# A change to a kernel

A Trainium2 kernel in Tile. Each change is traced through the code before it is run; then its result is given, and at the end why.

## The inputs

From the reference program:

~~~python
D_MODEL = 1024
BATCH = 1
SEQ = 512
DEPTH = 1
ATTN_HEADS = 8
ATTN_KV_HEADS = 2
ATTN_GROUP = ATTN_HEADS // ATTN_KV_HEADS
HEAD_DIM = 64
WINDOW = 128
BLOCK = 128
NUM_BUCKETS = 32
MAX_DISTANCE = 128
GLA_HEADS = 4
GLA_KEY_DIM = D_MODEL // 2
GLA_VAL_DIM = D_MODEL
GLA_HEAD_K = GLA_KEY_DIM // GLA_HEADS
GLA_HEAD_V = GLA_VAL_DIM // GLA_HEADS
GLA_GATE_RANK = 16
GLA_GATE_TAU = 16.0
GLA_CHUNK = 64
D_FF = -(-8 * D_MODEL // (3 * 256)) * 256
PLE_DIM = 256
EPS = 1e-6
SPLITS = (ATTN_HEADS * HEAD_DIM, ATTN_KV_HEADS * HEAD_DIM, ATTN_KV_HEADS * HEAD_DIM,
          GLA_KEY_DIM, GLA_KEY_DIM, GLA_VAL_DIM, GLA_GATE_RANK, GLA_VAL_DIM,
          D_MODEL, D_MODEL)
D_IN = (ATTN_HEADS * HEAD_DIM + 2 * ATTN_KV_HEADS * HEAD_DIM + 2 * GLA_KEY_DIM
        + 2 * GLA_VAL_DIM + GLA_GATE_RANK + 2 * D_MODEL)
kernel_name = "hybrid_swa_gla_gated_merge"
_first_inputs = setup_inputs
_narrow_inputs = setup_inputs
~~~

The reference program's inputs, by name, type and shape:

~~~text
x: float32 [1, 512, 1024]
p: float32 [1, 1, 512, 256]
w_in: float32 [1, 1024, 5904]
w_gk2: float32 [1, 16, 512]
b_gk: float32 [1, 512]
sinks: float32 [1, 8]
rel_table: float32 [32, 8]
w_proj_attn: float32 [1, 512, 1024]
w_proj_gla: float32 [1, 1024, 1024]
gla_norm: float32 [1, 256]
w_out: float32 [1, 1024, 1024]
norm_mix: float32 [1, 1024]
norm_ffn: float32 [1, 1024]
w_ffn_in: float32 [1, 1024, 5632]
w_ffn_out: float32 [1, 2816, 1024]
norm_ple: float32 [1, 1024]
w_ple_gate: float32 [1, 1024, 1024]
w_ple: float32 [1, 256, 1024]
norm_final: float32 [1024]
~~~

## The kernel

This version passes the check below. Parts that the changes do not touch are left out, as marked.

~~~python
from contextlib import ExitStack, nullcontext
from itertools import chain
import concourse.bass as bass
import concourse.tile as tile
from concourse import mybir
from concourse.masks import make_identity
from concourse._compat import with_exitstack
F32 = mybir.dt.float32
F32R = mybir.dt.float32r
U8 = mybir.dt.uint8
AF = mybir.ActivationFunctionType
ALU = mybir.AluOpType
AX = mybir.AxisListType
P = 128
S = 512
D = 1024
NT = S // P
KD = D // P
EPS = 1e-6
# ... lines 20 to 22 left out
C_QA, C_KA, C_VA = 0, 512, 640
# ... lines 24 to 53 left out
):
# ... lines 55 to 61 left out
    norm_mix, norm_ffn, norm_ple = norm_mix[0], norm_ffn[0], norm_ple[0]
    cpool = ctx.enter_context(tc.tile_pool(name="cpool", bufs=1))
    big = ctx.enter_context(tc.tile_pool(name="big", bufs=16))
    wp = ctx.enter_context(tc.tile_pool(name="wp", bufs=4))
    tp = ctx.enter_context(tc.tile_pool(name="tp", bufs=8))
    sm = ctx.enter_context(tc.tile_pool(name="sm", bufs=4))
    psum = ctx.enter_context(tc.tile_pool(name="psum", bufs=8, space=bass.MemoryType.PSUM))
    dram = ctx.enter_context(tc.tile_pool(name="dram", bufs=1, space=bass.MemoryType.DRAM))
    ALL = slice(None)
    def tok(t):
        return slice(t * P, (t + 1) * P)
    def a8(name, shape=(P, 4, S), dt=F32):
        return big.tile(list(shape), dt, tag="a8", name=name)
    def t2(name, shape=(P, 512), dt=F32):
        return tp.tile(list(shape), dt, tag="t2", name=name)
    def bank(name):
        return psum.tile([P, 512], F32, tag="ps", name=name)
    class Split:
        def __init__(self, name, n=KD):
            self.hi = [a8(f"{name}_h{i}", dt=F32R) for i in range(-(-n // 4))]
            self.lo = [a8(f"{name}_l{i}", dt=F32R) for i in range(-(-n // 4))]
        def part(self, i, *at):
            return self.hi[i][(ALL,) + at], self.lo[i][(ALL,) + at]
        def rows(self, k):
            return self.part(k // 4, k % 4, ALL)
        def tile(self, k, t):
            return self.part(k // 4, k % 4, tok(t))
    def split(dst, src, scale=None, eng=nc.vector):
        hi, lo = dst
        if scale is None:
            nc.scalar.copy(hi, src)
            eng.tensor_tensor(out=lo, in0=src, in1=hi.bitcast(F32), op=ALU.subtract)
        else:
            nc.scalar.activation(hi, src, AF.Copy, scale=scale)
            nc.vector.scalar_tensor_tensor(
                out=lo, in0=src, scalar=scale, in1=hi.bitcast(F32), op0=ALU.mult, op1=ALU.subtract
            )
    def mm3(ps, l, r, first, last):
        nc.tensor.matmul(ps, lhsT=l[0], rhs=r[0], start=first, stop=False)
        nc.tensor.matmul(ps, lhsT=l[0], rhs=r[1], start=False, stop=False)
        nc.tensor.matmul(ps, lhsT=l[1], rhs=r[0], start=False, stop=last)
# ... lines 103 to 108 left out
    wfo = w_ffn_out.rearrange("(k p) c -> p k c", p=P)
    wpgt = w_ple_gate.rearrange("(k p) c -> p k c", p=P)
    units = []
    def u_cols(name, mat, c0):
        for kh in range(2):
            units.append((f"{name}{kh}", (4, 256), [((ALL,), mat[:, 4 * kh : 4 * kh + 4, c0 : c0 + 256])]))
    def u_quad(name, mat, c0):
        units.append((name, None, [[((ALL,), mat[:, 4 * kh : 4 * kh + 4, c0 : c0 + 256])] for kh in range(2)]))
    def u_tok_quads(name, mat, c0):
        for u in range(4):
            units.append((f"{name}{u}", "toks", [mat.rearrange("p (two k) c -> p k two c", two=2)[:, u, :, c0 : c0 + 512]]))
    def u_row_quads(name, mat, k0, n, c0):
        for u in range(n // 2):
            units.append((f"{name}{u}", "rows", [mat[:, k0 + 2 * u : k0 + 2 * u + 2, c0 : c0 + 512]]))
    def u_rows(name, mat, k0, n, c0, ncol=512, per=2):
        for u in range(n // per):
            k = k0 + per * u
            units.append((f"{name}{u}", (per, ncol), [((ALL,), mat[:, k : k + per, c0 : c0 + ncol])]))
    for u in range(4):
        ks = slice(2 * u, 2 * u + 2)
        units.append(
            (
                f"v0{u}",
                (2, 400),
                [
                    ((ALL, ALL, slice(0, 128)), wk[:, ks, C_VA : C_VA + 128]),
                    ((ALL, ALL, slice(128, 400)), wk[:, ks, C_VG + 768 : C_VG + 1040]),
# ... lines 136 to 138 left out
    u_rows("v2", wk, 0, KD, C_VG + 512, 256, 4)
    units.append(("ka", (KD, 128), [((ALL,), wk[:, :, C_KA : C_KA + 128])]))
    u_tok_quads("v1", wk, C_VG)
    for i in range(2):
        halves = []
        for kh in range(2):
            halves.append([])
            for e in range(2):
                for g in range(2):
                    c0 = C_QA + (4 * g + 2 * i + e) * 64
                    dst = (ALL, ALL, slice(128 * e + 64 * g, 128 * e + 64 * g + 64))
                    halves[-1].append((dst, wk[:, 4 * kh : 4 * kh + 4, c0 : c0 + 64]))
        units.append((f"qa{i}", None, halves))
# ... lines 152 to 155 left out
    for i in range(4):
        u_cols(f"ga{i}", wk, C_GA + 256 * i)
        units.append(
            (
                f"pa{i}",
                (4, 256),
                [((slice(64 * g, 64 * g + 64),), wpa[g][:, :, 256 * i : 256 * i + 256]) for g in range(2)],
            )
        )
    for i in range(4):
        u_quad(f"gg{i}", wk, C_GG + 256 * i)
    for i in range(4):
        units.append((f"pg{i}", None, [[((ALL,), wpg[:, kh, :, 256 * i : 256 * i + 256])] for kh in range(2)]))
    for i in range(2):
        u_rows(f"wo{i}", wo, 0, KD, 512 * i)
    for i in range(2):
        u_rows(f"pl{i}", wpl, 0, 2, 512 * i)
    FFN = ((0, 8), (8, 8), (16, 6))
    for gi, (f0, nf) in enumerate(FFN):
        for i in range(nf // 2):
# ... lines 176 to 185 stand in the diff
        def __init__(self):
            self.raw, self.sums, self.ready = [], {}, []
            self.pos = 0
            self.after = None
            self.loads, self.parts = [], []
            for name, shape, pieces in units:
                first = len(self.loads)
                if shape is None:
                    self.loads += [(f"{name}r{kh}", (4, 256), src) for kh, src in enumerate(pieces)]
                    self.parts += [(f"{name}.{j}", ("cols", j), first) for j in range(4)]
                elif shape in ("rows", "toks"):
                    self.loads.append((f"{name}r", (2, 512), [((ALL,), pieces[0])]))
                    self.parts += [(f"{name}.{j}", (shape, j), first) for j in range(2)]
                else:
                    self.loads.append((f"{name}r", shape, pieces))
                    self.parts.append((name, ("all", 0), first))
        def load_to(self, i):
            while len(self.raw) <= min(i, len(self.loads) - 1):
                name, (kt, ncol), pieces = self.loads[len(self.raw)]
                t = wp.tile([P, kt, ncol], F32, tag="raw", name=name, bufs=self.RAW)
                for dst, src in pieces:
                    self.dma = nc.sync.dma_start(t[dst], src)
                self.raw.append(t)
        def sums_to(self, i):
            for name, (kind, j), r in self.parts[: i + 1]:
                if kind == "all" or j or r in self.sums:
                    continue
                def sub(out, a, b, op=ALU.subtract):
                    with tc.issue_after(self.after) if self.after else nullcontext():
                        nc.gpsimd.tensor_tensor(out=out, in0=a, in1=b, op=op)
                if kind == "cols":
                    self.load_to(r + 1)
                    w0, w1 = self.raw[r : r + 2]
                    a11, a21, a12, a22 = w0[:, :, 0:P], w0[:, :, P:], w1[:, :, 0:P], w1[:, :, P:]
                    self.sums[r] = st = [wp.tile([P, 2, 4, P], F32, tag="ws", name=f"{name}s{i}", bufs=2) for i in range(2)]
                    sub(st[0][:, 0], a21, a22, ALU.add)
                    sub(st[0][:, 1], st[0][:, 0], a11)
                    sub(st[1][:, 0], a12, st[0][:, 1])
                    sub(st[1][:, 1], a11, a21)
# ... lines 225 to 230 stand in the diff
                        sub(st[0][:, 0], a21, a22, ALU.add)
                        sub(st[0][:, 1], st[0][:, 0], a11)
                        sub(st[1][:, 0], a12, st[0][:, 1])
                        sub(st[1][:, 1], a11, a21)
                        continue
# ... lines 236 to 241 stand in the diff
                name, (kind, j), r = self.parts[n]
                self.load_to(r + 1 if kind == "cols" else r)
# ... lines 244 to 250 stand in the diff
                    if j == 0 and kind == "toks":
                        split(at(slice(0, 2)), self.raw[r][:, :, 0:256])
                        split(at(2), self.raw[r][:, 1, 256:512])
                    elif j == 0:
                        split(at(0), self.raw[r][:, 0, 0:256])
                        split(at(slice(1, 3)), self.raw[r][:, 1].rearrange("p (a b) -> p a b", a=2))
                    else:
                        for k in range(2):
                            split(at(slice(2 * k, 2 * k + 2)), self.sums[r][k])
                elif j == 0:
                    for kh in range(2):
                        split(at(kh), self.raw[r + kh][:, :, 0:P], eng=nc.gpsimd if kh and name[:2] in self.POOL else nc.vector)
                elif j == 3:
                    split(at(0), self.raw[r + 1][:, :, P:], eng=nc.gpsimd if name[:2] in self.POOL else nc.vector)
                else:
                    self.sums_to(n)
                    split(w, self.sums[r][j - 1])
                self.ready.append(w)
# ... lines 269 to 277 left out
    def aside(dst, src):
        with tc.issue_after(W.dma.ins):
            nc.sync.dma_start(dst, src)
    ident = cpool.tile([P, P], F32, name="ident")
    make_identity(nc, ident)
    ones = cpool.tile([P, 1], F32, name="ones")
    nc.gpsimd.memset(ones, 1.0)
    mhalf = cpool.tile([P, 1], F32, name="mhalf")
    nc.gpsimd.memset(mhalf, -0.5)
    orow = t2("orow", (1, P))
    nc.gpsimd.memset(orow, 1.0)
    junk = cpool.tile([P, 512], mybir.dt.bfloat16, name="junk")
    def gain_tile(dst, g):
        nc.gpsimd.dma_start(dst, g.rearrange("(o d) -> o d", o=1).broadcast_to([P, D]))
        return [(dst, ALL)]
    def rsqrt(a, name):
        r = sm.tile([P, 1], F32, tag="rstd", name=name)
        return r, nc.gpsimd.tensor_tensor(out=r, in0=a, in1=mhalf, op=ALU.pow)
    def mean_eps(ss, n, name, eps=EPS):
        r = sm.tile([P, 1], F32, tag="ms", name=name)
        nc.vector.tensor_scalar(out=r, in0=ss, scalar1=1.0 / n, scalar2=eps, op0=ALU.mult, op1=ALU.add)
        return r
    def add_mean(ss, n, rest, name):
        r = sm.tile([P, 1], F32, tag="ms2", name=name)
        nc.vector.scalar_tensor_tensor(out=r, in0=ss, scalar=1.0 / n, in1=rest, op0=ALU.mult, op1=ALU.add)
        return r
    def norm_a(src, gain, xn, name):
        s2 = sm.tile([P, 2], F32, tag="s2", name=name)
        for i in range(2):
            nc.scalar.activation(junk, src[:, i * 512 : (i + 1) * 512], AF.Square, accum_out=s2[:, i : i + 1])
        m = add_mean(s2[:, 1:2], D, mean_eps(s2[:, 0:1], D, name + "m"), name + "n")
        r, ins = rsqrt(m, name + "r")
        for g, cs in gain:
            nc.vector.scalar_tensor_tensor(out=xn[:, cs], in0=src[:, cs], scalar=r, in1=g, op0=ALU.mult, op1=ALU.mult)
        return ins
    def norm_b(xn, hT, tt, name):
        for half in range(2):
            ps = bank(f"{name}t{half}")
            for j in range(4):
                k = half * 4 + j
                nc.tensor.transpose(out=ps[:, tok(j)], in_=xn[:, tok(k)], identity=ident)
            split(hT.part(half, ALL, tok(tt)), ps.rearrange("p (j t) -> p j t", j=4))
    x0 = [a8(f"x0_{i}", (P, 2, D)) for i in range(2)]
    xn = a8("xn0", (P, 2, D))
    gmix = []
    grow = a8("grow", (1, D))
    nc.sync.dma_start(grow, norm_mix.rearrange("(o d) -> o d", o=1))
    for i in range(2):
        nc.sync.dma_start(x0[0][:, 0, i * 512 : (i + 1) * 512], x[tok(0), i * 512 : (i + 1) * 512])
    W.load_to(1)
    for t in range(1, NT):
        nc.sync.dma_start(x0[t // 2][:, t % 2, :], x[tok(t), :])
    for i in range(2):
        ps = bank(f"gm{i}")
        nc.tensor.matmul(ps, lhsT=orow, rhs=grow[:, i * 512 : (i + 1) * 512], start=True, stop=True)
        gmix.append((ps, slice(i * 512, (i + 1) * 512)))
    class HQuads(Split):
        def sums(self):
            raw = [a8(f"hr{kh}") for kh in range(2)]
            for h in (slice(0, 256), slice(256, 512)):
                for r, hi, lo in zip(raw, self.hi, self.lo):
                    nc.gpsimd.tensor_tensor(
                        out=r[:, :, h], in0=hi[:, :, h].bitcast(F32), in1=lo[:, :, h].bitcast(F32), op=ALU.add
                    )
            sub = lambda o, x, y: nc.vector.tensor_tensor(out=o, in0=x, in1=y, op=ALU.subtract)
            (r11, r12), (r21, r22) = ((r[:, :, 0:256], r[:, :, 256:512]) for r in raw)
            self.t = {x: a8(f"h_{x}", (P, 2, 4, 256), F32R) for x in ("t1", "t2", "t3", "t4")}
            for x, o, a, b in (("t1", r11, r12, r11), ("t3", r12, r22, r12), ("t2", r22, r22, r11), ("t4", r21, r22, r21)):
                sub(o, a, b)
                split((self.t[x][:, 0], self.t[x][:, 1]), o)
        def spill(self):
            self.kept = dram.tile([4, P, 2048], F32, name="h_t")
            for i, t in enumerate(self.t.values()):
                aside(self.kept[i], t.bitcast(F32).rearrange("p a k t -> p (a k t)"))
        def restore(self):
            for i, x in enumerate(self.t):
                t = a8(f"h_{x}b", (P, 2, 4, 256))
                aside(t.rearrange("p a k t -> p (a k t)"), self.kept[i])
                self.t[x] = t.bitcast(F32R)
        def q(self, x):
            if x[0] == "t":
                return self.t[x][:, 0], self.t[x][:, 1]
            return self.part(int(x[1]) - 1, ALL, slice(256 * (int(x[2]) - 1), 256 * int(x[2])))
        def at(self, x, u, ts):
            hi, lo = self.q(x)
            return hi[:, u, ts], lo[:, u, ts]
    hT = HQuads("h")
    kv = a8("kv", (P, 2, 512))
# ... lines 366 to 371 stand in the diff
    def n0b(t):
        norm_b(xn[:, t % 2, :], hT, t, f"n0_{t}")
    def tok_mms(ps, w, lhs, t, k0, nk, ncol, first, last):
        for k in range(nk):
            mm3(
                ps[:, :ncol],
                lhs.tile(k0 + k, t),
                (w[0][:, k, :], w[1][:, k, :]),
                first and k == 0,
                last and k == nk - 1,
            )
    def v0_evac(t, ps):
        nc.scalar.copy(v_a[:, t, :], ps[:, 0:128])
        nc.vector.tensor_copy(v_g[1][:, t, 256:512], ps[:, 128:384])
# ... lines 386 to 392 left out
    for t in range(NT):
        ps = bank(f"v0ps{t}")
        for u in range(4):
            if t == 0:
                us.append(W.take(f"v0{u}", 0))
            tok_mms(ps, us[u], hT, t, 2 * u, 2, 400, u == 0, u == 3)
# ... lines 399 to 403 left out
                W.split_to(W.pos + u - 1)
        v0_evac(t, ps)
    hT.sums()
    bgk = cpool.tile([P, 4], F32, name="bgk")
    glag = cpool.tile([P, 2], F32, name="glag")
    sink = cpool.tile([P, 8], F32, name="sink")
    rt = cpool.tile([32, 8], F32, name="rt")
    oh = t2("oh")
    band = t2("band")
    w2 = t2("w2")
    mraw = a8("mraw", (P, 8, P))
    nc.sync.dma_start(rt, rel_table)
    nc.sync.dma_start(oh[0:32, 0:NB], c_onehot)
    nc.sync.dma_start(band[0:8, 0:NB], c_band)
# ... lines 418 to 423 stand in the diff
    nc.vector.tensor_copy(masks, mraw)
    def tok_inner(name, lhs, k0, nk, ncol, evac, per=2):
        nu = nk // per
        pss = [bank(f"{name}ps{t}") for t in range(NT)]
        for u in range(nu):
            w = W.take(f"{name}{u}")
            for t in range(NT):
                tok_mms(pss[t], w, lhs, t, k0 + per * u, per, ncol, u == 0, u == nu - 1)
                if u == nu - 1:
                    evac(t, pss[t])
                if t % 2:
                    yield
    def tok_outer(name, lhs, k0, nk, ncol, evac, per=2, order=(0, 1, 2, 3)):
        nu = nk // per
        ws = [W.take(f"{name}{u}", 0) for u in range(nu)]
        for t in order:
            ps = bank(f"{name}ps{t}")
            for u in range(nu):
                tok_mms(ps, ws[u], lhs, t, k0 + per * u, per, ncol, u == 0, u == nu - 1)
                if u == nu - 1:
                    evac(t, ps)
                if t == order[-1]:
                    W.split_to(W.pos + u)
                if u % 2:
                    yield
    def fm_mms(ps, w, cols, rhs, k0, nk, first, last):
        for k in range(nk):
            mm3(ps, (w[0][:, k, cols], w[1][:, k, cols]), rhs.rows(k0 + k), first and k == 0, last and k == nk - 1)
    def fm_pair(name, rhs, evac):
        pss = [bank(f"{name}ps{e}") for e in range(2)]
        for kh in range(2):
            w = W.take(f"{name}{kh}")
            for e in range(2):
                fm_mms(pss[e], w, tok(e), rhs, 4 * kh, 4, kh == 0, kh == 1)
                if kh:
                    evac(e, pss[e])
                yield
    def quad_pair(name, act, c, evac):
        px, py, pz, pv = (bank(f"{name}p{x}") for x in "xyzv")
        H = (slice(0, 256), slice(256, 512))
# ... lines 464 to 467 left out
        def add(out, a, b, op=ALU.add):
            nc.vector.tensor_tensor(out=out, in0=a, in1=b, op=op)
        u2, u43 = t2(f"{name}u2"), t2(f"{name}u43")
# ... lines 471 to 473 left out
        nc.scalar.copy(p1, px[:, H[0]])
        product(py[:, H[0]], w, 1, "b21")
        add(c[0][:, H[0]], py[:, H[0]], p1)
# ... lines 477 to 479 left out
        product(pv[:, H[0]], w, 1, "t2")
        add(u2[:, H[0]], pv[:, H[0]], p1)
# ... lines 482 to 485 left out
        add(
            u43.rearrange("p (a b) -> p a b", a=2),
            pz.rearrange("p (a b) -> p a b", a=2),
            u2[:, H[0]].unsqueeze(1).broadcast_to([P, 2, 256]),
        )
        add(c[0][:, H[1]], px[:, H[1]], u43[:, H[0]])
        evac(0)
        add(c[1][:, H[1]], pz[:, H[0]], u43[:, H[1]])
# ... lines 494 to 496 left out
        add(c[1][:, H[0]], u43[:, H[1]], py[:, H[1]], ALU.subtract)
        evac(1)
        yield
    ROWS = (
        (("p1", "a11", 0), ("p2", "a12", 1), ("p3", "s4", 2)),
        (("p5", "s1", 0), ("p7", "s3", 1), ("p6", "s2", 2), ("p4", "a22", 3)),
    )
    TOKS = (
        (("p1", "b11", 0), ("p2", "b21", 1), ("p4", "t4", 2)),
        (("p5", "t1", 0), ("p6", "t2", 1), ("p3", "b22", 2), ("p7", "t3", 3)),
    )
    def quad_rows(name, act, n, evac, plan=ROWS):
        nu = n // 2
        ps = {f"p{i}": bank(f"{name}p{i}").rearrange("p (t c) -> p t c", t=2) for i in (1, 2, 3, 5, 7, 6, 4)}
        for u in range(nu):
            for j in range(2):
                w = W.take(f"{name}{u}.{j}")
                for p_, x, b in plan[j]:
                    for t in range(2):
                        mm3(
                            ps[p_][:, t],
                            act.at(x, u, tok(t)),
                            (w[0][:, b], w[1][:, b]),
                            u == 0 and t == 0,
                            u == nu - 1 and t == 1,
                        )
                yield
        add = lambda o, a, b, op=ALU.add: nc.vector.tensor_tensor(out=o, in0=a, in1=b, op=op)
        if plan is ROWS:
            d = [t2(f"{name}d{i}", (P, 2, 256)) for i in range(4)]
        else:
            d = [evac(1, 1), evac(0, 0), evac(0, 1), evac(1, 0)]
            evac = lambda *_: None
        nc.scalar.copy(d[0], ps["p1"])
        add(d[1], ps["p2"], d[0])
        evac(0, 0, d[1])
        add(d[0], ps["p6"], d[0])
        add(d[2], ps["p5"], d[0])
        add(d[2], ps["p3"], d[2])
        evac(0, 1, d[2])
        add(d[0], ps["p7"], d[0])
        add(d[3], d[0], ps["p4"], ALU.subtract)
        evac(1, 0, d[3])
        add(d[0], ps["p5"], d[0])
        evac(1, 1, d[0])
    def drive(stream, other=None, rate=1):
        for _ in stream:
            if other is not None:
                for _ in range(rate):
                    next(other, None)
    drive(tok_inner("v2", hT, 0, KD, 256, lambda t, ps: nc.scalar.copy(v_g[1][:, t, 0:256], ps[:, 0:256]), 4))
    ps = bank("bias_ps")
# ... lines 549 to 559 left out
        ps = bank("kaps")
# ... lines 561 to 576 left out
        ps = bank("gkT")
# ... lines 578 to 590 left out
        nc.scalar.activation(E, E, AF.Exp, scale=-1.0)
# ... lines 592 to 696 left out
    def gla_gate():
        for i in range(2):
            c = [t2(f"sil{i}{e}") for e in range(2)]
            def evac(e):
                aside(sild[2 * i + e], c[e])
# ... lines 702 to 710 left out
    v_g, sil, on = [None] * 2, [None] * 2, [None] * 2
# ... lines 712 to 719 left out
    def gla_head(h):
# ... lines 721 to 780 left out
        nc.scalar.activation(eg, G_, AF.Exp, scale=TAU)
# ... lines 782 to 791 left out
        nc.scalar.activation(kd, kd, AF.Exp, scale=TAU)
# ... lines 793 to 817 left out
        def output(c):
# ... lines 819 to 822 left out
            ss = sm.tile([P, 1], F32, tag="ss", name=f"os{h}{c}")
            nc.scalar.activation(junk[:, 0:256], po[:, 0:256], AF.Square, accum_out=ss)
            r, _ = rsqrt(mean_eps(ss, 256, f"om{h}{c}", EPS * P), f"or{h}{c}")
# ... lines 826 to 854 left out
        live, h, age = [], 0, 0
# ... lines 856 to 865 left out
    def gates_a():
        for i in range(4):
            sgs = {}
            def evac(e, ps):
                sgs[e] = t2(f"sga{i}{e}")
                nc.scalar.activation(sgs[e], ps, AF.Sigmoid)
# ... lines 872 to 884 left out
    class OgQuads:
        def __init__(self):
            self.b11 = a8("og_b11", (P, 2, 4, 256), F32R)
            self.two = {x: [a8(f"og_{x}{y}", (P, 2, 4, 256), F32R) for y in "hl"] for x in ("b2", "t1", "t3")}
# ... lines 889 to 894 left out
        def put(self, h, o):
            (b11, b12), (b21, b22) = ((o[:, e, 0:256], o[:, e, 256:512]) for e in range(2))
            sub = lambda o, x, y: nc.vector.tensor_tensor(out=o, in0=x, in1=y, op=ALU.subtract)
# ... lines 898 to 900 left out
            s1, s3 = (t2(f"ogs{i}{h}", (P, 2, 256)) for i in (1, 3))
# ... lines 902 to 914 left out
    def gates_g():
        for i in range(4):
            c = [t2(f"sgg{i}{e}") for e in range(2)]
            def evac(e):
                nc.scalar.activation(c[e], c[e], AF.Sigmoid)
                aside(mgd[i, 1, e], c[e])
# ... lines 921 to 929 left out
    for _ in range(4):
        next(gg)
        next(lin, None)
    for _ in lin:
# ... lines 934 to 937 left out
    for _ in ogs:
        pass
    for i in range(4):
# ... lines 941 to 944 left out
        def evac(e):
            nc.vector.tensor_tensor(out=c[e], in0=c[e], in1=mg[:, 1, e], op=ALU.mult)
            nc.vector.tensor_tensor(out=c[e], in0=c[e], in1=mg[:, 0, e], op=ALU.add)
            split(mx.rows(2 * i + e), c[e])
        drive(quad_pair(f"pg{i}", ogq, c, evac))
    class Quads:
        def __init__(self, name):
            self.name = name
            self.qs = {x: a8(f"{name}_{x}", (P, 2, 4, 256), F32R) for x in ("b11", "b21", "b22", "t1", "t2", "t3", "t4")}
            self.banks = {}
# ... lines 955 to 964 left out
        def column(self, t):
# ... lines 966 to 978 left out
            s1 = diff("t1", s12, b11)
            s2 = diff("t2", b22, s1)
# ... lines 981 to 983 left out
    class RowQuads:
        def __init__(self, name, n, spare=False):
            self.q = {"a11": (a8(f"{name}_a11", (P, 2, 4, 256), F32R), None, 0)}
            for pair in (("a12", "a22"), ("s1", "s2"), ("s3", "s4")):
                both = [a8(f"{name}_{pair[0]}{x}", (P, 2, 4, 256), F32R) for x in "hl"]
                for i, x in enumerate(pair):
                    self.q[x] = (*both, i)
            self.name = name
            self.spare = [("a11", 3), ("a12", 3), ("a22", 3)] if spare else None
        def at(self, x, j, ts=ALL):
            if x == "a21":
                x, j = self.spare[j]
            hi, lo, i = self.q[x]
            if lo is None:
                return hi[:, 0, j, ts], hi[:, 1, j, ts]
            return hi[:, i, j, ts], lo[:, i, j, ts]
        def put(self, j, c0, c1):
            h = (slice(0, 256), slice(256, 512))
            sub = lambda o, x, y, op=ALU.subtract: nc.vector.tensor_tensor(out=o, in0=x, in1=y, op=op)
            def pair(x, src):
                hi, lo, _ = self.q[x]
                split((hi[:, :, j, :], lo[:, :, j, :]), src)
            split(self.at("a11", j), c0[:, h[0]])
            pair("a12", c1.rearrange("p (a b) -> p a b", a=2))
            if self.spare:
                split(self.at("a21", j), c0[:, h[1]])
            yield
            s = t2(f"{self.name}s{j}0", (P, 2, 256))
            sub(s[:, 0], c0[:, h[1]], c1[:, h[1]], ALU.add)
            sub(s[:, 1], s[:, 0], c0[:, h[0]])
            pair("s1", s)
            yield
            s_ = t2(f"{self.name}s{j}1", (P, 2, 256))
            sub(s_[:, 0], c0[:, h[0]], c0[:, h[1]])
            sub(s_[:, 1], c1[:, h[0]], s[:, 1])
            pair("s3", s_)
            yield
        def tile(self, k, t):
            return self.at(f"a{t // 2 + 1}{k % 2 + 1}", k // 2, tok(t % 2))
    xr = [a8(f"xr{i}", (P, 2, D)) for i in range(2)]
    def xrow(t):
        return xr[t // 2][:, t % 2, :]
    for t in range(NT):
        nc.gpsimd.dma_start(xrow(t), x[tok(t), :])
    gffn = a8("gffn", (P, D))
    gffn = gain_tile(gffn, norm_ffn)
    pin = a8("pin", (P, NT, 256))
    nc.gpsimd.dma_start(pin, p.rearrange("(t p) d -> p t d", p=P))
    def add_x(i, then=None):
        def evac(t, ps):
            dst = xrow(t)[:, i * 512 : (i + 1) * 512]
            with tc.high_priority(offset=2000):
                nc.vector.tensor_tensor(out=dst, in0=dst, in1=ps, op=ALU.add)
            if then is not None:
                then(t)
        return evac
    class Normed:
        def __init__(self, gain, name, order, lag, quads=False):
            self.gain, self.name, self.order, self.lag, self.quads = gain, name, order, lag, quads
            self.xn = [a8(f"{name}xn{i}", (P, 2, D)) for i in range(lag)]
            self.hT = (Quads if quads else Split)(name)
        def at(self, t):
            i = self.order.index(t)
            return self.xn[i // 2 % self.lag][:, i % 2, :]
        def then(self, t):
            with tc.high_priority(offset=2000):
                ins = norm_a(xrow(t), self.gain, self.at(t), f"{self.name}{t}").ins
            W.after = W.after or ins
            i = self.order.index(t)
            if i >= self.lag:
                self.done(self.order[i - self.lag])
            if self.quads and i == 3:
                self.hT.column(0)
        def done(self, t):
            if self.quads:
                self.hT.transposes(self.at(t), t)
                if t == 3:
                    self.hT.column(1)
            else:
                norm_b(self.at(t), self.hT, t, f"{self.name}{t}")
    pT_ = a8("pT", (P, 2, 2, S), F32R)
    def p_transposed():
        for k in range(2):
            ps = bank(f"pt{k}")
            for t in range(NT):
                nc.tensor.transpose(out=ps[:, tok(t)], in_=pin[:, t, tok(k)], identity=ident)
            split((pT_[:, 0, k, :], pT_[:, 1, k, :]), ps)
            yield
    class PT:
        def tile(self, k, t):
            return pT_[:, 0, k, tok(t)], pT_[:, 1, k, tok(t)]
    drive(tok_inner("wo0", mx, 0, KD, 512, add_x(0)), p_transposed())
    h2 = Normed(gffn, "h2", (0, 2, 1, 3), 1, True)
    drive(tok_outer("wo1", mx, 0, KD, 512, add_x(1, h2.then), order=h2.order))
    pwd = dram.tile([NT, P, D], F32, name="pwd")
    def p_proj():
        for i in range(2):
            def evac(t, ps):
                o = t2(f"pl{i}{t}o")
                nc.scalar.copy(o, ps)
                aside(pwd[t, :, 512 * i : 512 * i + 512], o)
            yield from tok_inner(f"pl{i}", PT(), 0, 2, 512, evac)
    pp = p_proj()
    next(pp)
# ... lines 1088 to 1096 stand in the diff
                gs, us = ([t2(f"{x}{gi}{i}{e}") for e in range(2)] for x in "gu")
                def silu(e):
                    nc.scalar.activation(gs[e], gs[e], AF.Silu)
                def mult(e):
                    nc.vector.tensor_tensor(out=us[e], in0=us[e], in1=gs[e], op=ALU.mult)
                yield from quad_pair(f"fg{gi}{i}", h2.hT, gs, silu)
                yield from quad_pair(f"fu{gi}{i}", h2.hT, us, mult)
# ... lines 1104 to 1115 stand in the diff
                next(puts[0], None)
        spread(inner())
        spread(quad_rows(f"fo{gi}0", act, nf, add_quarter(0)))
# ... lines 1119 to 1176 stand in the diff
]
def _shape_constants():
    import math
    import numpy as np
    u = np.arange(NB)
    dist = 255 - u
    valid = (dist >= 0) & (dist < 128)
    d = np.clip(dist, 0, 127)
    large = 16 + (np.log(np.maximum(d, 16) / 16.0) / math.log(8.0) * 16).astype(np.int32)
    bucket = np.where(d < 16, d, np.minimum(large, 31))
    onehot = ((np.arange(32)[:, None] == bucket[None, :]) & valid[None, :]).astype(np.float32)
    band = np.repeat(np.where(valid, 0.0, NEG).astype(np.float32)[None, :], 8, axis=0)
    s, t = np.arange(P)[:, None], np.arange(P)[None, :]
    ms = [(s // (2 * b) == t // (2 * b)) & (s // b % 2 == 0) & (t // b % 2 == 1) for b in LEVELS] + [s == t]
    masks = np.stack(ms, axis=1).astype(np.float32)
    return {"c_onehot": onehot, "c_band": band, "c_masks": np.ascontiguousarray(masks)}
def kernel(**inputs):
# ... lines 1194 to 1202 left out
    for name, a in arrays.items():
        args.append(nc.dram_tensor(name, a.shape, mybir.dt.from_np(a.dtype), kind="ExternalInput").ap())
    args.append(nc.dram_tensor("out", (1, S, D), F32, kind="ExternalOutput").ap())
# ... lines 1206 to 1209 left out
~~~

## The check

Each version is built for the chip and then run in the instruction-level simulator with its race detector on. The run must end, and the outputs must be finite and agree with the reference within bounds. A version can fail by a data race, a semaphore race, a deadlock, NaN or inf, wrong values, a read of memory that it has not written, or a refusal by the build. The simulator fills memory that was never written with NaN and refuses most reads of bytes that still belong to an earlier tile. Tile gives a tile its slot at its first write; tiles of one tag take their slots in the order in which the code first writes them, while other ready work may be reordered; a deadlock over slots is found when the kernel is built. The race detector takes semaphore waits and drains, with what follows from them, as order. Queue order serves between TensorE's matmuls and transposes, except in the row-tile case below; on another engine it does not order a compute instruction's write after an earlier compute instruction's read, whatever the distance. It also counts as data races, when nothing orders them, two engines on one PSUM bank and 32-partition quadrant, reads included; two matmuls from different row tiles of one tiling mode into one bank and quadrant; and two Pool instructions in which different Q7 cores both read or both write the same 16 partitions, the cores being counted from each operand's start partition. A wait on an engine's compute instruction covers its earlier compute instructions. Most reads of SBUF or PSUM bytes last written under another tensor's name are refused, padding included.

## Change 1, to the kernel above

~~~diff
--- before.py
+++ after.py
@@ -176,10 +176,10 @@
             u_quad(f"fg{gi}{i}", wfi, (f0 + 2 * i) * P)
             u_quad(f"fu{gi}{i}", wfi, D_FF + (f0 + 2 * i) * P)
         for i in range(2):
-            (u_rows if (gi, i) == (2, 1) else u_row_quads)(f"fo{gi}{i}", wfo, f0, nf, 512 * i)
-    GATE = ((0, 512, 2), (512, 256, 4), (768, 256, 4))
-    for i, (c0, ncol, per) in enumerate(GATE):
-        u_rows(f"gt{i}", wpgt, 0, KD, c0, ncol, per)
+            u_row_quads(f"fo{gi}{i}", wfo, f0, nf, 512 * i)
+    u_rows("gt0", wpgt, 0, KD, 0, 256)
+    u_row_quads("gt1", wpgt, 0, KD, 256)
+    u_rows("gt2", wpgt, 0, KD, 768, 256, 4)
     class Weights:
         RAW, SUMS, AHEAD = 4, 5, 2
         POOL = ("qk",)
@@ -225,6 +225,8 @@
                 else:
                     self.load_to(r)
                     w = self.raw[r]
+                    if name[:2] == "gt":
+                        self.gain(name[:4], r)
                     self.sums[r] = st = [t2(f"{name}s{i}", (P, 2, 256)) for i in range(2)]
                     if kind == "toks":
                         a11, a21, a12, a22 = w[:, 0, 0:256], w[:, 0, 256:512], w[:, 1, 0:256], w[:, 1, 256:512]
@@ -236,6 +238,11 @@
                     sub(st[0], w[:, :, 256:512], w[:, 0, :].rearrange("p (a b) -> p a b", a=2))
                     sub(st[1][:, 0], w[:, 1, 256:512], st[0][:, 0])
                     sub(st[1][:, 1], st[1][:, 0], w[:, 1, 0:256])
+        def gain(self, name, r):
+            kt, ncol = self.loads[r][1]
+            k0 = int(name[3:]) * kt
+            g = gple[:, k0 : k0 + kt, :].broadcast_to([P, kt, ncol])
+            nc.gpsimd.tensor_tensor(out=self.raw[r], in0=self.raw[r], in1=g, op=ALU.mult)
         def split_to(self, i):
             while len(self.ready) <= min(i, len(self.parts) - 1):
                 n = len(self.ready)
@@ -244,7 +251,10 @@
                 shape = {"all": self.loads[r][1], "cols": (1 if j == 3 else 2, 4, P), "rows": (3 + j, 256), "toks": (3 + j, 256)}[kind]
                 w = tuple(wp.tile([P, *shape], F32R, tag=f"w{x}", name=f"{name}_{x}") for x in "hl")
                 at = lambda *k: (w[0][(ALL,) + k], w[1][(ALL,) + k])
-                if kind == "all":
+                if kind == "all" and name[:2] == "gt":
+                    self.gain(name, r)
+                    split(w, self.raw[r], eng=nc.gpsimd)
+                elif kind == "all":
                     split(w, self.raw[r])
                 elif kind in ("rows", "toks"):
                     self.sums_to(n)
@@ -366,6 +376,7 @@
     k_aT = kv[:, 0, :]
     v_a = kv[:, 1, :].rearrange("p (t d) -> p t d", t=NT)
     v_g = [a8(f"v_g{i}", (P, NT, 512)) for i in range(2)]
+    gple = cpool.tile([P, KD, 1], F32, name="gple")
     gk_low = cpool.tile([P, NT, 16], F32, name="gk_low")
     def n0a(t):
         return norm_a(x0[t // 2][:, t % 2, :], gmix, xn[:, t % 2, :], f"n0_{t}")
@@ -418,6 +429,7 @@
     nc.sync.dma_start(w2[0:16, :], w_gk2)
     nc.sync.dma_start(bgk, b_gk.rearrange("(h d) -> d h", d=P))
     nc.sync.dma_start(sink, sinks.rearrange("(o h) -> o h", o=1).broadcast_to([P, 8]))
+    nc.sync.dma_start(gple, norm_ple.rearrange("(k p o) -> p k o", p=P, o=1))
     nc.sync.dma_start(glag, gla_norm.rearrange("(j d) -> d j", d=P))
     nc.sync.dma_start(mraw, c_masks)
     masks = cpool.tile([P, 8, P], U8, name="masks")
@@ -1088,9 +1100,59 @@
     next(pp)
     h2.done(NT - 1)
     drive(pp)
+    class XQuads:
+        def __init__(self):
+            self.q, self.part, self.rs = [], {}, {}
+        def at(self, x, j, ts=ALL):
+            pair, i = {"a11": ("a1", 0), "a21": ("a1", 1), "a12": ("a2", 0), "a22": ("a2", 1)}.get(x, (f"s{(int(x[1]) + 1) // 2}", 1 - int(x[1]) % 2))
+            q = self.q[j // 2][pair]
+            return q[:, 0, i, j % 2, ts], q[:, 1, i, j % 2, ts]
+        def tile(self, k, t):
+            return self.at(f"a{t // 2 + 1}{k % 2 + 1}", k // 2, tok(t % 2))
+        def half(self, i):
+            self.q.append({x: a8(f"x{i}_{x}", (P, 2, 2, 2, 256), F32R) for x in ("a1", "a2", "s1", "s2")})
+            h = (slice(0, 256), slice(256, 512))
+            sub = lambda o, x, y, op=ALU.subtract: nc.vector.tensor_tensor(out=o, in0=x, in1=y, op=op)
+            for j in range(2):
+                def pair(x, src, eng=nc.vector):
+                    q = self.q[i][x]
+                    split((q[:, 0, :, j, :], q[:, 1, :, j, :]), src.rearrange("p (a b) -> p a b", a=2), eng=eng)
+                cs = []
+                for x in ("a1", "a2"):
+                    ps = bank(f"x{i}{j}{x}")
+                    k = 4 * i + 2 * j + len(cs)
+                    for t in range(NT):
+                        nc.tensor.transpose(out=ps[:, tok(t)], in_=xrow(t)[:, tok(k)], identity=ident)
+                    pair(x, ps)
+                    cs.append(ps)
+                    yield
+                c0, c1 = cs
+                s = t2(f"x{i}{j}s")
+                nc.scalar.copy(s[:, h[0]], c0[:, h[1]])
+                sub(s[:, h[0]], s[:, h[0]], c1[:, h[1]], ALU.add)
+                sub(s[:, h[1]], s[:, h[0]], c0[:, h[0]])
+                pair("s1", s, nc.gpsimd)
+                yield
+                s_ = t2(f"x{i}{j}s_")
+                nc.scalar.copy(s_[:, h[0]], c0[:, h[0]])
+                sub(s_[:, h[0]], s_[:, h[0]], c0[:, h[1]])
+                sub(s_[:, h[1]], c1[:, h[0]], s[:, h[1]])
+                pair("s2", s_, nc.gpsimd)
+                yield
+            for t in range(NT):
+                ss = sm.tile([P, 1], F32, tag="s2", name=f"x{i}{t}s")
+                nc.scalar.activation(junk, xrow(t)[:, 512 * i : 512 * i + 512], AF.Square, accum_out=ss)
+                if i == 0:
+                    self.part[t] = m = cpool.tile([P, 1], F32, name=f"x3{t}")
+                    nc.vector.tensor_scalar(out=m, in0=ss, scalar1=1.0 / D, scalar2=EPS, op0=ALU.mult, op1=ALU.add)
+                else:
+                    m = add_mean(ss, D, self.part[t], f"x{i}{t}m")
+                    self.rs[t] = cpool.tile([P, 1], F32, name=f"r3{t}")
+                    nc.gpsimd.tensor_tensor(out=self.rs[t], in0=m, in1=mhalf, op=ALU.pow)
+    xT = XQuads()
     for gi, (f0, nf) in enumerate(FFN):
         lastg = gi == len(FFN) - 1
-        act = RowQuads(f"act{gi}", nf, lastg)
+        act = RowQuads(f"act{gi}", nf)
         puts = [iter(())]
         def inner():
             for i in range(nf // 2):
@@ -1104,12 +1166,10 @@
                 for _ in puts[0]:
                     pass
                 puts[0] = act.put(i, *us)
-        later = []
         def add_quarter(i):
             def evac(a, b, c):
                 dst = xr[a][:, :, 512 * i + 256 * b : 512 * i + 256 * b + 256]
-                add = lambda: nc.vector.tensor_tensor(out=dst, in0=dst, in1=c, op=ALU.add)
-                later.append(add) if lastg and a else add()
+                nc.vector.tensor_tensor(out=dst, in0=dst, in1=c, op=ALU.add)
             return evac
         def spread(stream):
             for _ in stream:
@@ -1119,58 +1179,63 @@
         if not lastg:
             drive(quad_rows(f"fo{gi}1", act, nf, add_quarter(1)))
         else:
-            g2 = a8("g2", (P, 2, D))
-            gple, gfin = gain_tile(g2[:, 0, :], norm_ple), gain_tile(g2[:, 1, :], norm_final)
-            h3 = Normed(gple, "h3", (0, 1, 2, 3), 2)
-            def then(t):
-                h3.then(t)
-                while t and later:
-                    later.pop()()
-            drive(tok_outer(f"fo{gi}1", act, 0, nf, 512, add_x(1, then)))
+            drive(quad_rows(f"fo{gi}1", act, nf, add_quarter(1)), xT.half(0), 2)
     yt = a8("yt", (P, 2, D))
     pw = [a8(f"pw{i}", (P, NT, 512)) for i in range(2)]
     for i in range(2):
         aside(pw[i], pwd.rearrange("t p d -> p t d")[:, :, 512 * i : 512 * i + 512])
+    gfin = gain_tile(a8("gfin", (P, D)), norm_final)
     part, rs = {}, {}
     def finish(t):
         y = yt[:, t % 2, :]
         nc.scalar.activation(y[:, 0:384], xrow(t)[:, 0:384], AF.Copy, scale=rs[t])
         nc.vector.tensor_scalar_mul(y[:, 384:1024], xrow(t)[:, 384:1024], rs[t])
         nc.sync.dma_start(out[tok(t), :], y)
-    def ple_evac(i):
-        c0, ncol, _ = GATE[i]
-        def evac(t, ps):
-            cs = slice(c0, c0 + ncol)
-            xs = xrow(t)[:, cs]
-            sg = t2(f"sgp{i}{t}")[:, :ncol]
-            sig = nc.scalar.activation(sg, ps[:, :ncol], AF.Sigmoid)
-            nc.vector.tensor_tensor(out=sg, in0=sg, in1=pw[c0 // 512][:, t, c0 % 512 : c0 % 512 + ncol], op=ALU.mult)
-            nc.vector.tensor_tensor(out=xs, in0=xs, in1=sg, op=ALU.add)
-            ss = sm.tile([P, 1], F32, tag="ss", name=f"nf{t}{i}s")
-            nc.scalar.activation(junk[:, :ncol], xs, AF.Square, accum_out=ss)
-            if i == 0:
+    def gate(x, c0, ts, out, src):
+        nt, ncol = len(ts), 256
+        for a, t in enumerate(ts):
+            sig = nc.scalar.activation(out[:, a, :], src[:, a, :], AF.Sigmoid, scale=xT.rs[t])
+        pws = pw[c0 // 512][:, ts[0] : ts[0] + nt, c0 % 512 : c0 % 512 + ncol]
+        nc.vector.tensor_tensor(out=out, in0=out, in1=pws, op=ALU.mult)
+        nc.vector.tensor_tensor(out=x, in0=x, in1=out, op=ALU.add)
+        for a, t in enumerate(ts):
+            ss = sm.tile([P, 1], F32, tag="ss", name=f"nf{t}_{c0}s")
+            nc.scalar.activation(junk[:, :ncol], x[:, a, :], AF.Square, accum_out=ss)
+            if t not in part:
                 part[t] = cpool.tile([P, 1], F32, name=f"nf{t}")
                 nc.vector.tensor_scalar(out=part[t], in0=ss, scalar1=1.0 / D, scalar2=EPS, op0=ALU.mult, op1=ALU.add)
-            elif i == 1:
+            elif c0 < 768:
                 nc.vector.scalar_tensor_tensor(
                     out=part[t], in0=ss, scalar=1.0 / D, in1=part[t], op0=ALU.mult, op1=ALU.add
                 )
             else:
-                m = add_mean(ss, D, part[t], f"nf{t}m")
-                r, _ = rsqrt(m, f"nf{t}r")
-            nc.vector.tensor_tensor(out=xs, in0=xs, in1=gfin[0][0][:, cs], op=ALU.mult)
-            if i == 0 and t < 2:
-                h3.done(t + 2)
-            if i == 2:
+                rs[t], _ = rsqrt(add_mean(ss, D, part[t], f"nf{t}m"), f"nf{t}r")
+        g = gfin[0][0][:, c0 : c0 + ncol].unsqueeze(1).broadcast_to([P, nt, ncol])
+        nc.vector.tensor_tensor(out=x, in0=x, in1=g, op=ALU.mult)
+        return sig
+    def gate_evac(c0, final=False):
+        def evac(t, ps):
+            raw = t2(f"sg{c0}{t}", (P, 1, 256))
+            x = xr[t // 2][:, t % 2 : t % 2 + 1, c0 : c0 + 256]
+            sig = gate(x, c0, (t,), raw, ps[:, :256].rearrange("p (o c) -> p o c", o=1))
+            if final:
                 if t:
                     with tc.issue_after(sig.ins):
                         finish(t - 1)
-                rs[t] = r
                 if t == NT - 1:
                     finish(t)
         return evac
-    for i, (c0, ncol, per) in enumerate(GATE):
-        drive(tok_outer(f"gt{i}", h3.hT, 0, KD, ncol, ple_evac(i), per))
+    def gate_quarter(a, b, c):
+        c0 = 256 + 256 * b
+        gate(xr[a][:, :, c0 : c0 + 256], c0, (2 * a, 2 * a + 1), c, c)
+    g0, later = tok_inner("gt0", xT, 0, KD, 256, gate_evac(0)), xT.half(1)
+    for n in (0, 0, 2, 8):
+        next(g0)
+        for _ in range(n):
+            next(later, None)
+    drive(g0, later, 2)
+    drive(quad_rows("gt1", xT, KD, gate_quarter))
+    drive(tok_outer("gt2", xT, 0, KD, 256, gate_evac(768, True), 4))
 _INS = [
     "x", "p", "w_in", "w_gk2", "b_gk", "sinks", "rel_table", "w_proj_attn", "w_proj_gla", "gla_norm",
     "w_out", "norm_mix", "norm_ffn", "w_ffn_in", "w_ffn_out", "norm_ple", "w_ple_gate", "w_ple", "norm_final",
~~~

### Trace

**Step 1. Hunks in order.**
- Units: `fo21` becomes `u_row_quads` (6 parts). The gates become `gt0` (4 loads of (2,256)), `gt1` (4 row quads, columns 256..767) and `gt2` (2 loads of (4,256)).
- `sums_to`: `gain` is applied before the sums of `gt` row quads.
- New `gain`: Pool multiplies `raw[r]` in place by `gple`.
- `split_to`: "all" `gt` parts get `gain`, then a split with Pool.
- `gple`: cpool [P,8,1], loaded on SP.
- `XQuads`: four a8 tiles per half, `ps` banks, t2 tiles `s` and `s_`, cpool `x3{t}`, `r3{t}`.
- `act` loses `spare`; `later` is removed; `fo21` runs as `quad_rows` beside `xT.half(0)`.
- Tail: `gfin` alone, `gate`, `gate_evac`, `gate_quarter`, and the new drive order.

**Step 2. Unit names and gain indices.** `k0 = int(name[3:]) * kt`. `gt03` gives 3*2=6, rows 6..7. `gt21` gives 1*4=4, rows 4..7. For `gt12.0`, `name[:4]` is `gt12`, the load shape is (2,512), so k0=4. Each matches the k range its unit loads. Could a row quad be gained twice? `r in self.sums` skips a second visit, and `split_to` calls `self.sums_to(n)` before reading raw. "All" parts are split once. The operand [P,2,1] broadcast to [P,2,512] is in SBUF, legal for Pool. `gple` is written by an SP DMA traced in the mask section, long before any `gt` part; the view `(k p o) -> p k o` has 8*128*1 = 1024 elements. Indices agree.

**Step 3. Strassen operands.** In `RowQuads`, s1=a21+a22, s2=s1-a11, s3=a11-a21, s4=a12-s2. In `half`, c0 is feature block 4i+2j and c1 the next. `s[h0]` = c0[h1]+c1[h1], `s[h1]` = s[h0]-c0[h0], `s_[h0]` = c0[h0]-c0[h1], `s_[h1]` = c1[h0]-s[h1]: the same four. In `at`, s1→("s1",0), s2→(3//2=1, 1), s3→("s2",0), s4→(5//2=2, 1). a21 is index 1 of "a1", filled from c0's second half. For "a11" the eagerly evaluated default uses `int("1")`, harmless.

**Step 4. Operand rules.** Does a VectorE instruction take two PSUM inputs? Each pair first goes through `nc.scalar.copy` into `s` or `s_`, so each `sub` has one bank input. The Trainium skill (PSUM) says a second PSUM input would read as zeros, so those copies matter. Pool splits are only of `s`, `s_` and raw, all SBUF. `pair(x, ps)` keeps the Vector default. No Pool operand is in PSUM.

**Step 5. PSUM slots during `fo21`.** nf=6 gives six yields with `half(0)` advanced twice at each. After fo210.0: p1,p2,p3 are written, then x00a1, x00a2 (5). Then p5,p7,p6 (8), and p4 is the ninth. It needs x00a1 released, whose readers (`s`, `s_`, the splits) need only the transposes and t2 slots, not p4. Next x01a1 takes the last slot, and x01a2 is again a ninth. x01a1 cannot go free without x01a2, since `sub(s[:, h[1]], s[:, h[0]], c0...)` follows the add of c1. Does this close a cycle? Seven slots are held by the p banks until the end of `quad_rows`. The remaining fo21 matmuls need no new bank, and ready work may be reordered past the waiting transpose. `nc.scalar.copy(d[0], ps["p1"])` frees p1, provided d[0] has a t2 slot.

**Step 6. t2 slots at that point.** x01's `s` and `s_` both have first writes that read only c0, so they take slots and stay. With SUMS=5, the sums ahead of the last fo21 part (index 5) reach index 10 or 11, both in `gt10`: two tiles. The exact expression in `take` is left out; either plausible reading gives one load. Sum: 2+2+4 d tiles = 8, the pool size; d[0] alone already releases p1. The fo212 sums are freed by their split, which needs w slots freed by fo21 matmuls that are not blocked. gt10's raw slot needs gt00 released by its split, which waits on fo21 matmuls alone. At x00, the tiles before `s` are the fo21 sums (six at most) and fo20's d tiles, whose adds are ready. No cycle is found, though the margin is tight.

**Step 7. Big slots.** xr 2 + hT 7 + act 7 = 16 in the FFN. After the last `inner` the seven hT tiles go: 2+7+4 for x0 = 13, pw 2 and gfin 1 make 16. The second half waits for act's release, which fo21's matmuls give. Later 2+8+2+1+yt 1 = 14. Each XQuads tile is 2*2*2*256*4 = 8192 bytes, an a8 slot.

**Step 8. Order of `half(1)` and `gt0`.** `tok_inner` yields twice per u. The loop gives four yields (u=0,1), which use j=0,1 in `q[0]`. `half(1)` is advanced 2+8=10 times; it has eight yields and ends on the ninth, statistics included. Then u=2 reads `q[1]`, complete. `xT.rs[t]` exists before the evacuation at u=3. `half(0)` needs nine advances and gets 12. Banks: 4 for gt0 and 4 for x1 = 8.

**Step 9. Which x is read.** `half(0)` reads columns 0..511, finished by fo20; fo21 writes 512..1023. `half(1)` follows fo21's evacuations. The first gate write comes after every transpose. The dependencies are tracked on xr.

**Step 10. Gate arithmetic.** rs*(x @ (g·W)) equals the normalized product. Columns: 0..255, then c0=256 and 512, then 768. `pw[512//512][:, ., 0:256]` is right. `part` is made at c0=0, added to at 256 and 512, and finished at 768. d[1], d[2], d[3] are not read after their evac; d[0] is evacuated last, so in-place sigmoid is safe. Squares are taken before the `gfin` multiply. `finish(t-1)` follows all four column groups.

**Step 11. Names and space.** sm `x00s` and t2 `x00s` share a name in different pools. Whether the builder uniquifies names is not printed; the two have separate pool and tag. cpool grows by nine small tiles, about 288 bytes if padded to 32 each; the total cannot be formed because parts are left out.

**Step 12. `act` without spare.** Only `a21` through `tile` used it, and `quad_rows` with ROWS never asks for a21. The removed `later` closures have their adds done directly. fo20's u=2 comes after four advances of the last `put`, whose three operand stages are then done.

**Step 13. Weighing.** No fault is found. The riskiest access is x01a2's first write, with seven p banks and x01a1 live; `nc.scalar.copy(d[0], ps["p1"])` closes it by releasing a bank without needing x01a2. Residual risk is a slot deadlock first, then space or names at build. The forecast is a pass.

Verdict before the run: it passes the check (chance of passing: 77 in 100).

### Result

The version deadlocked.

~~~text
DeadlockException: Deadlock detected!
Tile x01a2_9693 (needed by I-9694, InstMatmult from kernel.py::1125) is waiting for a slot of tag 'ps' of pool 'psum' (bufs=8); all of that tag's slots are held by fo21p1_9567, fo21p2_9568, fo21p3_9569, fo21p4_9573, fo21p5_9570, fo21p6_9572, fo21p7_9571, x01a1_9686.
Tile gt10.0_h_9995 (needed by I-9997, InstTensorCopy from kernel.py::92) is waiting for a slot of tag 'wh' of pool 'wp' (bufs=4); all of that tag's slots are held by gt00_h_9742, gt01_h_9789, gt02_h_9847, gt03_h_9884.
Tile gt20r_10001 (needed by I-10002, InstDMACopy from kernel.py::207) is waiting for a slot of tag 'raw' of pool 'wp' (bufs=4); all of that tag's slots are held by gt10r_9747, gt11r_9794, gt12r_9852, gt13r_9889.
If the tiles on a line above must be live at the same time, raise bufs= for their tag or give some of them another tag.
  line 1271, in kernel: with tile.TileContext(nc) as tc:
~~~

## Trying a fix

All seven `fo21` banks and `x01a1` are held, so `x01a2` waits. The `wh` slots are already with `gt00` to `gt03`, so the `fo21` matmuls are not what is missing; p1 lacks its reader `nc.scalar.copy(d[0], ps["p1"])`. Tile keeps accesses of two engines to one bank in program order. On `x01a1`, ScalarE's copy into `s_` stands behind VectorE's `sub(s[:, h[1]], s[:, h[0]], c0[:, h[0]])`, which needs the add of `c1`, hence `x01a2`. `d[0]` may not be first written before `s_`, an earlier `t2` tile, which closes the cycle; step 6 overlooked this. The change's late `s_` copy set it off. A repair must give `s_` its first write before anything that needs `c1`. Moving that copy needs no extra bank; the `gt` lines follow from the blockage.

~~~diff
--- before.py
+++ after.py
@@ -1129,11 +1129,11 @@
                 c0, c1 = cs
                 s = t2(f"x{i}{j}s")
+                s_ = t2(f"x{i}{j}s_")
                 nc.scalar.copy(s[:, h[0]], c0[:, h[1]])
+                nc.scalar.copy(s_[:, h[0]], c0[:, h[0]])
                 sub(s[:, h[0]], s[:, h[0]], c1[:, h[1]], ALU.add)
                 sub(s[:, h[1]], s[:, h[0]], c0[:, h[0]])
                 pair("s1", s, nc.gpsimd)
                 yield
-                s_ = t2(f"x{i}{j}s_")
-                nc.scalar.copy(s_[:, h[0]], c0[:, h[0]])
                 sub(s_[:, h[0]], s_[:, h[0]], c0[:, h[1]])
                 sub(s_[:, h[1]], c1[:, h[0]], s[:, h[1]])
~~~

Both copies now need only `x01a1`. With `s`, `s_` and two likely `gt10` sums in `t2`, `d[0]` takes a fifth of eight slots, p1 is read and its bank goes to `x01a2`. The peak of live `t2` tiles stays at eight, six sums and two of `x00`, and the order of tiles in the tag is unchanged. The values are the same. What remains is a fault in the gate tail that the deadlock hid. Chance of passing: 83 in 100.

The patched version passed the check.

The pass confirms that the earlier `s_` copy frees the `ps` cycle and that no later fault shows; the patched version was not run on a chip. It cures the fault at no printed cost to the change. "A repair must give `s_` its first write" is too strong: copying all of `x01a1` to SBUF first, so that its bank is free before any reader that needs `c1`, would break the same wait; it needs room for the copy. The `gt10` count rests on the left-out `take`.

## Why change 1 failed

The deciding rules are that Tile serializes two engines' accesses to one bank within a tensor, so a later read by another engine waits for an earlier one, and, stated with the check, that tiles of one tag are first written in code order. Together they carried a wait from a PSUM bank into the tag `t2`.

Before the change `fo21` ran through `tok_outer` with one product bank per token tile, and `norm_b` read each transposed bank with one `split`, which needed no second bank.

On a chip. The build stops while the instructions are being ordered, so no program exists and nothing reaches a chip.

The trace in hindsight. The forecast was wrong. Step 5 reached the ninth bank and saw that `x01a1` cannot go free without `x01a2`. It relied on `nc.scalar.copy(d[0], ps["p1"])` to free a bank, "provided d[0] has a t2 slot". Step 13 dropped the proviso, and its claim that this copy releases a bank without needing `x01a2` is false: `d[0]` comes after `s_` in `t2`, and `s_` needed `x01a2`.

Step 6 tested the proviso by counting slots and by the data that the first writes read, not by the order of accesses on the bank. Its remark that the first writes of `s` and `s_` read only `c0` is true of their data, but it does not follow that `s_` takes its slot: its copy comes on the same bank behind a VectorE read that needs `c1`. The printed code showed that order, and the patch, which changes nothing else, passes. The count of `t2` slots was not what failed.

Steps 5 and 6 did show the danger: a demand for nine banks against eight, with the relief written after the stalled block and in a second tag that the block also uses.

To carry over. When a generator is interleaved with another that holds most PSUM slots, add the slots both hold at each first write. If the sum exceeds `bufs`, follow the relieving instruction through the slots and first-write order of every tag it uses, and through the order of accesses on each bank that those first writes read, before ruling out a deadlock.
